# MLP up-projection: accumulation of the three high/low products in `gemm_c` and the evacuation of its PSUM result

A Trainium2 kernel in Tile, reviewed for correctness before it was run.

## The reference

~~~python
import jax, jax.numpy as jnp
from jax import lax
import numpy as np
D_MODEL = 2048
BATCH = 1
SEQ = 256
DEPTH = 2
N_A_LAYERS = DEPTH // 2
N_B_LAYERS = DEPTH - N_A_LAYERS
RWKV_HEAD_DIM = 64
RWKV_HEADS = D_MODEL // RWKV_HEAD_DIM
DECAY_LORA = max(32, int(round(1.8 * D_MODEL ** 0.5 / 32)) * 32)
AAA_LORA = max(32, int(round(1.8 * D_MODEL ** 0.5 / 32)) * 32)
GATE_LORA = max(32, int(round(0.6 * D_MODEL ** 0.8 / 32)) * 32)
N_MIX = 6
GN_EPS = 64e-5
L2_EPS = 1e-12
HEAD_DIM = 64
N_Q_HEADS = D_MODEL // HEAD_DIM
N_KV_HEADS = max(1, N_Q_HEADS // 8)
Q_PER_KV = N_Q_HEADS // N_KV_HEADS
WINDOW = 128
BLOCK = 128
ROPE_THETA = 10000.0
D_FF = 4 * D_MODEL
RMS_EPS = 1e-6
kernel_name = "yoco_rwkv7_swa_sink_hybrid"
def rms_norm(x, gain):
    xf = x.astype(jnp.float32)
    y = xf * lax.rsqrt(jnp.mean(xf * xf, axis=-1, keepdims=True) + RMS_EPS)
    return (y * gain.astype(jnp.float32)).astype(x.dtype)
def rope(x, pos):
    half = x.shape[-1] // 2
    inv_freq = jnp.power(ROPE_THETA, -jnp.arange(half, dtype=jnp.float32) / half)
    ang = pos.astype(jnp.float32)[:, None] * inv_freq[None, :]
    cos = jnp.cos(ang)[None, :, None, :]
    sin = jnp.sin(ang)[None, :, None, :]
    xf = x.astype(jnp.float32)
    x1, x2 = xf[..., :half], xf[..., half:]
    return jnp.concatenate([x1 * cos - x2 * sin, x2 * cos + x1 * sin], axis=-1).astype(x.dtype)
def squared_relu_mlp(xn, w_up, w_down):
    return jnp.square(jax.nn.relu(xn @ w_up)) @ w_down
def wkv7_scan(r, decay, k, v, a, b):
    bsz, _, h, n = r.shape
    def step(S, inp):
        r_t, w_t, k_t, v_t, a_t, b_t = inp
        sa = jnp.einsum('bhvk,bhk->bhv', S, a_t)
        S = S * w_t[:, :, None, :] + sa[..., None] * b_t[:, :, None, :] + v_t[..., None] * k_t[:, :, None, :]
        y_t = jnp.einsum('bhvk,bhk->bhv', S, r_t)
        return S, y_t
    xs = (jnp.moveaxis(r, 1, 0), jnp.moveaxis(decay, 1, 0), jnp.moveaxis(k, 1, 0),
          jnp.moveaxis(v, 1, 0), jnp.moveaxis(a, 1, 0), jnp.moveaxis(b, 1, 0))
    S0 = jnp.zeros((bsz, h, n, n), jnp.float32)
    _, y = lax.scan(step, S0, xs)
    return jnp.moveaxis(y, 0, 1)
def rwkv7_time_mix(xn, mix, w_rkv, w0, w1, w2, a0, a1, a2, g1, g2, k_k, k_a, r_k, ln_w, ln_b, w_out):
    bsz, t, c = xn.shape
    h, n = RWKV_HEADS, RWKV_HEAD_DIM
    f32 = jnp.float32
    xx = jnp.pad(xn[:, :-1], ((0, 0), (1, 0), (0, 0))) - xn
    lerp = lambda i: xn + xx * mix[i]
    r = lerp(0) @ w_rkv[0]
    k = lerp(1) @ w_rkv[1]
    v = lerp(2) @ w_rkv[2]
    w_log = -jax.nn.softplus(-(w0 + jnp.tanh(lerp(3) @ w1) @ w2).astype(f32)) - 0.5
    decay = jnp.exp(-jnp.exp(w_log))
    a = jax.nn.sigmoid((a0 + (lerp(4) @ a1) @ a2).astype(f32))
    g = jax.nn.sigmoid(lerp(5) @ g1) @ g2
    kk = (k * k_k).astype(f32).reshape(bsz, t, h, n)
    kk = kk / jnp.maximum(jnp.sqrt(jnp.sum(kk * kk, axis=-1, keepdims=True)), L2_EPS)
    k = k.astype(f32) * (1.0 + (a - 1.0) * k_a.astype(f32))
    rh = r.astype(f32).reshape(bsz, t, h, n)
    kh = k.reshape(bsz, t, h, n)
    vh = v.astype(f32).reshape(bsz, t, h, n)
    ah = a.reshape(bsz, t, h, n)
    y = wkv7_scan(rh, decay.reshape(bsz, t, h, n), kh, vh, -kk, kk * ah)
    mu = jnp.mean(y, axis=-1, keepdims=True)
    var = jnp.mean(jnp.square(y - mu), axis=-1, keepdims=True)
    y = (y - mu) * lax.rsqrt(var + GN_EPS)
    y = y * ln_w.astype(f32).reshape(h, n) + ln_b.astype(f32).reshape(h, n)
    y = y + jnp.sum(rh * kh * r_k.astype(f32), axis=-1, keepdims=True) * vh
    y = y.reshape(bsz, t, c).astype(xn.dtype)
    return (y * g) @ w_out
def banded_sink_attention(q, k, v, sinks):
    bsz, t, _, d = q.shape
    nb = t // BLOCK
    qb = q.reshape(bsz, nb, BLOCK, N_KV_HEADS, Q_PER_KV, d)
    kb = k.reshape(bsz, nb, BLOCK, N_KV_HEADS, d)
    vb = v.reshape(bsz, nb, BLOCK, N_KV_HEADS, d)
    padw = ((0, 0), (1, 0), (0, 0), (0, 0), (0, 0))
    k_band = jnp.concatenate([jnp.pad(kb[:, :-1], padw), kb], axis=2)
    v_band = jnp.concatenate([jnp.pad(vb[:, :-1], padw), vb], axis=2)
    s = jnp.einsum('bnqkgd,bnskd->bnkgqs', qb, k_band).astype(jnp.float32) * (d ** -0.5)
    qpos = jnp.arange(BLOCK)[:, None] + BLOCK
    kpos = jnp.arange(2 * BLOCK)[None, :]
    diff = qpos - kpos
    in_window = (diff >= 0) & (diff < WINDOW)
    not_pad = (jnp.arange(nb)[:, None, None] > 0) | (kpos[None] >= BLOCK)
    valid = in_window[None] & not_pad
    s = jnp.where(valid[None, :, None, None], s, -jnp.inf)
    sink = jnp.broadcast_to(
        sinks.astype(jnp.float32).reshape(N_KV_HEADS, Q_PER_KV)[None, None, :, :, None, None],
        s.shape[:-1] + (1,))
    p = jax.nn.softmax(jnp.concatenate([s, sink], axis=-1), axis=-1)[..., :-1]
    o = jnp.einsum('bnkgqs,bnskd->bnqkgd', p.astype(v.dtype), v_band)
    return o.reshape(bsz, t, N_Q_HEADS, d)
def swa_cross_layer(xn, k_shared, v_shared, pos, w_q, q_norm, sinks, w_o):
    bsz, t, _ = xn.shape
    q = (xn @ w_q).reshape(bsz, t, N_Q_HEADS, HEAD_DIM)
    q = rope(rms_norm(q, q_norm), pos)
    o = banded_sink_attention(q, k_shared, v_shared, sinks)
    return o.reshape(bsz, t, N_Q_HEADS * HEAD_DIM) @ w_o
def setup_inputs(seed: int = 0) -> dict:
    key = jax.random.key(seed)
    ks = list(jax.random.split(key, 40))
    f32 = jnp.float32
    nxt = lambda: ks.pop()
    nrm = lambda shape, scale: jax.random.normal(nxt(), shape, f32) * scale
    D, nA, nB = D_MODEL, N_A_LAYERS, N_B_LAYERS
    H, N = RWKV_HEADS, RWKV_HEAD_DIM
    return {
        "x": nrm((BATCH, SEQ, D), 1.0),
        "a_norm": 1.0 + nrm((nA, D), 0.02),
        "a_mix": jax.random.uniform(nxt(), (nA, N_MIX, D), f32),
        "a_w_rkv": nrm((nA, 3, D, D), D ** -0.5),
        "a_w0": jax.random.uniform(nxt(), (nA, D), f32, -6.0, 0.0),
        "a_w1": nrm((nA, D, DECAY_LORA), D ** -0.5),
        "a_w2": nrm((nA, DECAY_LORA, D), 0.1 * DECAY_LORA ** -0.5),
        "a_a0": nrm((nA, D), 0.5),
        "a_a1": nrm((nA, D, AAA_LORA), D ** -0.5),
        "a_a2": nrm((nA, AAA_LORA, D), 0.1 * AAA_LORA ** -0.5),
        "a_g1": nrm((nA, D, GATE_LORA), D ** -0.5),
        "a_g2": nrm((nA, GATE_LORA, D), GATE_LORA ** -0.5),
        "a_k_k": 0.85 + nrm((nA, D), 0.05),
        "a_k_a": 1.0 + nrm((nA, D), 0.05),
        "a_r_k": nrm((nA, H, N), 0.1),
        "a_ln_x_w": 1.0 + nrm((nA, D), 0.02),
        "a_ln_x_b": nrm((nA, D), 0.02),
        "a_w_out": nrm((nA, D, D), D ** -0.5),
        "mlp_norm": 1.0 + nrm((DEPTH, D), 0.02),
        "mlp_w_up": nrm((DEPTH, D, D_FF), D ** -0.5),
        "mlp_w_down": nrm((DEPTH, D_FF, D), D_FF ** -0.5),
        "kv_norm": 1.0 + nrm((D,), 0.02),
        "w_kv": nrm((D, 2 * N_KV_HEADS * HEAD_DIM), D ** -0.5),
        "k_norm": 1.0 + nrm((HEAD_DIM,), 0.02),
        "b_norm": 1.0 + nrm((nB, D), 0.02),
        "b_w_q": nrm((nB, D, N_Q_HEADS * HEAD_DIM), D ** -0.5),
        "b_q_norm": 1.0 + nrm((nB, HEAD_DIM), 0.02),
        "b_sinks": nrm((nB, N_Q_HEADS), 0.5),
        "b_w_o": nrm((nB, N_Q_HEADS * HEAD_DIM, D), (N_Q_HEADS * HEAD_DIM) ** -0.5),
    }
def reference(x, a_norm, a_mix, a_w_rkv, a_w0, a_w1, a_w2, a_a0, a_a1, a_a2, a_g1, a_g2,
              a_k_k, a_k_a, a_r_k, a_ln_x_w, a_ln_x_b, a_w_out,
              mlp_norm, mlp_w_up, mlp_w_down,
              kv_norm, w_kv, k_norm,
              b_norm, b_w_q, b_q_norm, b_sinks, b_w_o):
    bsz, t, _ = x.shape
    pos = jnp.arange(t, dtype=jnp.int32)
    h = x
    k_shared = None
    v_shared = None
    for layer in range(DEPTH):
        if layer < N_A_LAYERS:
            i = layer
            h = h + rwkv7_time_mix(rms_norm(h, a_norm[i]), a_mix[i], a_w_rkv[i], a_w0[i], a_w1[i], a_w2[i],
                                   a_a0[i], a_a1[i], a_a2[i], a_g1[i], a_g2[i], a_k_k[i], a_k_a[i],
                                   a_r_k[i], a_ln_x_w[i], a_ln_x_b[i], a_w_out[i])
        else:
            if layer == N_A_LAYERS:
                kv = rms_norm(h, kv_norm) @ w_kv
                k_s, v_s = jnp.split(kv, 2, axis=-1)
                k_shared = rope(rms_norm(k_s.reshape(bsz, t, N_KV_HEADS, HEAD_DIM), k_norm), pos)
                v_shared = v_s.reshape(bsz, t, N_KV_HEADS, HEAD_DIM)
            j = layer - N_A_LAYERS
            h = h + swa_cross_layer(rms_norm(h, b_norm[j]), k_shared, v_shared, pos,
                                    b_w_q[j], b_q_norm[j], b_sinks[j], b_w_o[j])
        h = h + squared_relu_mlp(rms_norm(h, mlp_norm[layer]), mlp_w_up[layer], mlp_w_down[layer])
    return h
_drawn_inputs = setup_inputs
def setup_inputs(seed=0):
    import zlib
    import numpy as np
    out = dict(_drawn_inputs(seed))
    spreads = {}
    factors = {'a_norm': 2.826,
     'a_w1': 8.0,
     'a_w2': 8.0,
     'a_k_k': 2.78,
     'a_ln_x_w': 5.281,
     'a_ln_x_b': 5.145,
     'kv_norm': 8.0,
     'k_norm': 8.0,
     'b_norm': 8.0,
     'b_q_norm': 8.0,
     'b_sinks': 64.0}
    for name, (base, spread) in spreads.items():
        noise = np.random.default_rng([zlib.crc32(name.encode()), seed]).standard_normal(out[name].shape)
        drawn = base * np.exp(spread * noise) if base else spread * noise
        out[name] = __import__('jax').numpy.asarray(drawn.astype(out[name].dtype))
    for name, factor in factors.items():
        out[name] = (out[name] * factor).astype(out[name].dtype)
    return out
~~~

## The kernel before

This version passed the check below.

Parts that the change does not touch are left out, as marked.

~~~python
import math
from collections import deque
from itertools import chain
from contextlib import ExitStack
import numpy as np
import concourse.bass as bass
import concourse.tile as tile
from concourse import mybir
F32 = mybir.dt.float32
F32R = mybir.dt.float32r
AF = mybir.ActivationFunctionType
ALU = mybir.AluOpType
AX = mybir.AxisListType
P = 128
T = 256
D = 2048
KT = D // P
NPAIR = 16
NCH = 4
FF = 8192
RMS_EPS = 1e-6
GN_EPS = 64e-5
EM = math.exp(-0.5)
NXA, NXB = 32, 16
F1 = (5.0, 0.7, 3.0, 2.5, 3.0)
FM = 1.4
FS = 1.3
SIDE = 0.6
LW = 17.0
LP = 4.5
M0 = 17
PH, PR = 6, (5, 8)
PG = 4
PB = dict(acc=2, ps=2, mg=2, y=1, gn=1)
WB = dict(rv=3, bt=2, st=2, sv=2, ta=2, sq=2, ei=2, nr=2, mk=1)
VECS = ["a_norm", "mix0", "mix1", "mix2", "mix3", "mix4", "mix5", "w0", "a0", "k_k", "k_a", "r_k",
        "ln_w", "ln_b", "mlp_norm0", "kv_norm", "b_norm", "mlp_norm1"]
VI = {n: i for i, n in enumerate(VECS)}
# ... lines 39 to 76 left out
CST, CAT = _consts()
# ... lines 78 to 84 left out
class K:
    def __init__(self, tc, d, out, stop=None, dbg=None):
        self.tc, self.nc, self.d, self.out, self.stop, self.dbg = tc, tc.nc, d, out, stop, dbg or {}
    def c(self, name):
        o, w = CAT[name]
        return self.cst[:, o:o + w]
    def c2(self, name):
        o, w = CAT2[name]
        return self.cst2[:, o:o + w]
    def vec(self, name, kt):
        i = VI[name] * KT + kt
        return self.par[:, i:i + 1]
    def xlt(self, name, dt=F32R, tag="xa"):
        shape = [P, 2, T] if dt == F32R else [P, 512]
        return self.xl.tile(shape, dt, tag=tag, bufs=NXA if tag == "xa" else NXB, name=name)
    def t2(self, tag, name):
        return self.wk.tile([P, 512], F32, tag=tag, bufs=WB[tag], name=name)
    def ps(self, name, tag="ps"):
        return self.pp.tile([P, 512], F32, tag=tag, bufs=PB[tag], name=name)
    def acc(self, name):
        self.nacc += 1
        return self.ps(name, self.acc_tags[self.nacc % len(self.acc_tags)])
    def split(self, raw, q, name):
        return self.high_low(raw[q // 2][:, (q % 2) * 512:(q % 2 + 1) * 512], name)
    def high_low(self, src, name):
        nc = self.nc
        k, n = src.shape
        wh = self.wsp.tile([P, 512], F32R, tag="wh", name=f"wh_{name}")[:k, :n]
        wl = self.wsp.tile([P, 512], F32R, tag="wl", name=f"wl_{name}")[:k, :n]
        nc.scalar.activation(wh, src, AF.Copy)
        nc.vector.tensor_tensor(wl, src, wh.bitcast(F32), ALU.subtract)
        return wh, wl
    def load(self, src, name):
        raws = []
        for a in range(0, src.shape[1], 1024):
            b = min(a + 1024, src.shape[1])
            raw = self.wraw.tile([P, 1024], F32, tag="raw", name=f"raw_{name}_{a}")
            self.nc.sync.dma_start(raw[:, :b - a], src[:, a:b])
            raws.append(raw)
        return raws
    def gemm_c(self, src, xt, name):
        nc = self.nc
        raw = self.load(src.rearrange("p k c -> p (k c)"), name)
        ps = self.acc(f"ps_{name}")
        for q in range(4):
            wh, wl = self.split(raw, q, f"{name}_{q}")
            for j in range(4):
                kt = 4 * q + j
                nc.tensor.matmul(ps, wh[:, j * P:(j + 1) * P], xt[kt].rearrange("p a t -> p (a t)"),
                                 start=(kt == 0), stop=False, skip_group_check=True)
                nc.tensor.matmul(ps[:, :T], wl[:, j * P:(j + 1) * P], xt[kt][:, 0, :],
                                 start=False, stop=(kt == KT - 1), skip_group_check=True)
        return ps
    def gemm_t(self, srcs, xt, name, evac):
        nc = self.nc
        pss = [self.acc(f"ps_{name}_{t}") for t in range(2)]
        nk = 4 * len(srcs)
        def part(t, kb, wh, wl):
            tt = slice(t * P, (t + 1) * P)
            nc.tensor.matmul(pss[t], xt[kb][:, 0, tt], wh, start=(kb == 0), stop=False)
            nc.tensor.matmul(pss[t], xt[kb][:, 1, tt], wh, start=False, stop=False)
            nc.tensor.matmul(pss[t], xt[kb][:, 0, tt], wl, start=False, stop=(kb == nk - 1))
        todo = []
        for g, src in enumerate(srcs):
            raw = self.load(src.rearrange("p k c -> p (k c)"), f"{name}_{g}")
            for q in range(4):
                kb = 4 * g + q
                todo.append((kb, *self.split(raw, q, f"{name}_{g}_{q}")))
                if kb != nk - 2:
                    with self.tc.manual_schedule(engines={mybir.EngineType.PE}):
                        for t in range(2):
                            for w in todo:
                                part(t, *w)
                    todo = []
        for t in range(2):
            evac(t, pss[t])
    def rsqrt(self, v, n, name):
        y = self.sm.tile([P, n], F32, tag=f"ry{n}", bufs=2, name=f"y_{name}")
        self.nc.gpsimd.tensor_tensor(y, v, self.mhalf[:, :n], ALU.pow)
        return y
    def rstd(self, h, name, vector=False):
        nc = self.nc
        ss = self.sm.tile([P, 2, 4], F32, tag="ss", name=f"ss_{name}")
        for t in range(2):
            for n in range(4):
                on_v = vector and n % 2 == 0
                if vector:
                    junk = self.t2("sv" if on_v else "ei", f"junk_{name}{t}{n}")
                else:
                    junk = self.sm.tile([P, 512], mybir.dt.bfloat16, tag="junk", name=f"junk_{name}{t}{n}")
                if on_v:
                    nc.vector.scalar_tensor_tensor(junk, h[t][n], 1.0, h[t][n], ALU.mult, ALU.mult,
                                                   accum_out=ss[:, t, n:n + 1])
                else:
                    nc.scalar.activation(junk, h[t][n], AF.Square, accum_out=ss[:, t, n:n + 1])
        v = self.sm.tile([P, 2], F32, tag="ssv", name=f"v_{name}")
        nc.vector.tensor_reduce(v, ss, AX.X, ALU.add)
        nc.vector.tensor_scalar(v, v, 1.0 / D, RMS_EPS, ALU.mult, ALU.add)
        return self.rsqrt(v, 2, name)
    def rstd_row(self, rs, name):
        nc = self.nc
        ps = self.ps(f"rb_{name}")
        for t in range(2):
            dg = self.sm.tile([P, P], F32, tag="dg", name=f"dg_{name}{t}")
            nc.vector.tensor_scalar(dg, self.c("ident"), rs[:, t:t + 1], None, ALU.mult)
            nc.tensor.matmul(ps[:, t * P:(t + 1) * P], self.ones, dg, start=True, stop=True)
        rb = self.sm.tile([P, T], F32, tag="rb", name=f"rbs_{name}")
        nc.scalar.activation(rb, ps[:, :T], AF.Copy)
        return rb
    def xT(self, h, gains, name, tags, banks=("ps",)):
        res = [[] for _ in gains]
        for g in range(KT // 2):
            self.xT_part(g, h, gains, name, tags, banks, res)
        return res
    def xT_part(self, g, h, gains, name, tags, banks, res):
# ... lines 200 to 206 left out
        for jj in range(2):
            kt = 2 * g + jj
            src = ps[:, jj * T:(jj + 1) * T]
            for i, gn in enumerate(gains):
                x = self.xlt(f"x_{name}{i}_{kt}", F32R, tags[i][kt // 8])
                nc.scalar.activation(x[:, 0, :], src, AF.Copy, scale=self.vec(gn, kt))
                nc.vector.scalar_tensor_tensor(x[:, 1, :], src, self.vec(gn, kt), x[:, 0, :].bitcast(F32),
                                               ALU.mult, ALU.subtract)
                res[i].append(x)
    def run(self):
        tc, nc, d = self.tc, self.nc, self.d
        with ExitStack() as es:
            self.cp = es.enter_context(tc.tile_pool(name="cp", bufs=1))
            self.xl = es.enter_context(tc.tile_pool(name="xl", bufs=1))
            self.wraw = es.enter_context(tc.tile_pool(name="wraw", bufs=4))
            self.wsp = es.enter_context(tc.tile_pool(name="wsp", bufs=3))
            self.cst = self.cp.tile([P, CST.shape[1]], F32, name="cst")
            self.par = self.cp.tile([P, len(VECS) * KT], F32, name="par")
            self.ones = self.cp.tile([P, P], F32, name="ones")
# ... lines 226 to 229 left out
            self.mhalf = self.cp.tile([P, 8], F32, name="mhalf")
            h = None
            nc.vector.memset(self.mhalf, -0.5)
            self.pp = es.enter_context(tc.tile_pool(name="pp", bufs=1, space=bass.MemoryType.PSUM))
            self.nacc = 0
            for stop, accs, part in (("rwkv", ("acc",), self.rwkv_in_order),
# ... lines 236 to 239 left out
                with tc.tile_pool(name=f"sm{stop}", bufs=1) as self.sm:
# ... lines 241 to 258 left out
    def fill(self, us):
        self.due = max(self.due, -2.0) + us
        while self.due > 0 and self.queue:
            c = next(self.queue[0], None)
            if c is None:
                self.queue.popleft()
            else:
                self.due -= c
                self.sdue += c
            while self.sdue > SIDE and self.side:
                self.side.popleft()()
                self.sdue -= SIDE
        if not self.queue:
            self.due = 0.0
    def drain(self, gen):
        for _ in gen:
            pass
    def product(self, src, xt, name, done, bank="acc"):
        nc = self.nc
        src = src.rearrange("p k c -> p (k c)")
        ps = self.ps(f"ps_{name}", bank)
        for q in range(4):
            if q % 2 == 0:
                raw = self.load(src[:, 512 * q:512 * q + 1024], f"{name}_{q}")
            wh, wl = self.split(raw, q % 2, f"{name}_{q}")
            for j in range(4):
                kt = 4 * q + j
                nc.tensor.matmul(ps, wh[:, j * P:(j + 1) * P], xt[kt].rearrange("p a t -> p (a t)"),
                                 start=(kt == 0), stop=False, skip_group_check=True)
                nc.tensor.matmul(ps[:, :T], wl[:, j * P:(j + 1) * P], xt[kt][:, 0, :],
                                 start=False, stop=(kt == KT - 1), skip_group_check=True)
                if kt == KT - 1:
                    done(ps)
                yield 0.32
    def rwkv(self):
        tc, nc, d = self.tc, self.nc, self.d
        with ExitStack() as es:
            wk = es.enter_context(tc.tile_pool(name="wk", bufs=1))
            dr = es.enter_context(tc.tile_pool(name="dr", bufs=1, space=bass.MemoryType.DRAM))
# ... lines 298 to 300 left out
            self.sp = [dr.tile([2, P, S1W - T], F32, name=f"sp{c}") for c in range(NPAIR // 2)]
            self.za = [dr.tile([64, 32, 64], F32, name=f"za{i}") for i in range(2)]
            self.zx = [dr.tile([4, 32, 32, 64], F32, name=f"zx{i}") for i in range(2)]
            hv = self.cp.tile([P, 4 * KT], F32, name="hv")
            def pv(name):
                i = VI[name] * KT
                return self.par[:, i:i + KT]
            nc.vector.tensor_scalar(hv[:, 0:16], pv("w0"), 0.5, None, ALU.mult)
            nc.vector.tensor_scalar(hv[:, 16:32], pv("a0"), 0.5, None, ALU.mult)
            nc.vector.tensor_scalar(hv[:, 32:48], pv("k_a"), 0.5, None, ALU.mult)
            nc.vector.tensor_scalar(hv[:, 48:64], pv("k_a"), -0.5, 1.0, ALU.mult, ALU.add)
            self.hv = hv
            self.bones = self.cp.tile([P, P], F32R, name="bones")
            nc.vector.tensor_copy(self.bones, self.c("bones"))
            x = self.load_h0
            rs = self.rstd(x, "x", True)
            xn = [None] * KT
            banks = ("acc", "acc", "mg", "mg", "ps", "ps", "y", "gn")
            xps = []
            for g in range(KT // 2):
                if g % 2 == 0:
                    for t in range(2):
                        if t == 0:
                            nc.vector.tensor_scalar(x[t][g // 2], x[t][g // 2], rs[:, t:t + 1], None, ALU.mult)
                        else:
                            nc.scalar.activation(x[t][g // 2], x[t][g // 2], AF.Copy, scale=rs[:, t:t + 1])
                ps = self.ps(f"xT{g}", banks[g])
                for jj in range(2):
# ... lines 329 to 333 left out
            def lerp(i, kt, dst):
                nc.vector.scalar_tensor_tensor(dst, xn[kt][:, T:], self.vec(f"mix{i}", kt), xn[kt][:, :T],
                                               ALU.mult, ALU.add)
            def lerp_pool(i, kt, dst):
                nc.scalar.activation(dst, xn[kt][:, T:], AF.Copy, scale=self.vec(f"mix{i}", kt))
                nc.gpsimd.tensor_tensor(dst, dst, xn[kt][:, :T], ALU.add)
            def lerp_hl(i, nm, kt, f):
                lf = wk.tile([P, T], F32, tag="lf", bufs=2, name=f"lf{nm}{kt}")
                f(i, kt, lf)
                o = self.xlt(f"l{nm}{kt}")
                nc.scalar.activation(o[:, 0, :], lf, AF.Copy)
                nc.vector.tensor_tensor(o[:, 1, :], lf, o[:, 0, :].bitcast(F32), ALU.subtract)
                return o
            def key_done(s):
                ks = self.t2("rv", f"k_{s}").rearrange("p (j t) -> p j t", j=2)
                return ks, [lambda ps, j=j: self.join(ks[:, j], ps, f"k{2 * s + j}") for j in range(2)]
            xk = [None] * KT
            kss = {}
            first = []
# ... lines 353 to 356 left out
            for q in range(4):
                with tc.high_priority(offset=0):
                    for kt in range(4 * q, 4 * q + 4):
                        xn[kt] = self.xlt(f"xn{kt}", F32, "xb")
                        src = xps[kt // 2][:, (kt % 2) * T:(kt % 2 + 1) * T]
                        nc.scalar.activation(xn[kt][:, :T], src, AF.Copy, scale=self.vec("a_norm", kt))
                        nc.gpsimd.tensor_tensor(xn[kt][:, T + 1:], xn[kt][:, :T - 1], xn[kt][:, 1:T], ALU.subtract)
                        nc.gpsimd.tensor_scalar(xn[kt][:, T:T + 1], xn[kt][:, 0:1], -1.0, None, ALU.mult)
# ... lines 365 to 392 left out
            self.hwa = [wk.tile([96, 2, T], F32R, name=f"hwa{i}") for i in range(2)]
# ... lines 394 to 409 left out
            def g_lora():
# ... lines 411 to 415 left out
                self.sg = [wk.tile([P, 2, T], F32R, name=f"sg{i}") for i in range(2)]
# ... lines 417 to 593 left out
    def join(self, dst, ps, name):
        nc = self.nc
        lo = self.wk.tile([P, T], F32, tag="lo", bufs=1, name=f"lo_{name}")
# ... lines 597 to 600 left out
    def key_low(self, p):
        nc, d, wk = self.nc, self.d, self.wk
        J = range(2)
        pd = wk.tile([P, 2, NCH, 65], F32, tag="pd", bufs=1, name=f"pd{p}")
        nc.gpsimd.memset(pd[:, :, :, 0:1], 0.0)
        ta = self.pair2("ta", f"ta{p}")
        raw = self.wraw.tile([P, 1024], F32, tag="raw", name=f"raw_wa{p}")[:96, :512]
# ... lines 608 to 624 left out
    def key_norm(self, p, k, side):
        nc = self.nc
        J = range(2)
# ... lines 628 to 637 left out
        v8 = self.sm.tile([P, 8], F32, tag="v8", bufs=2, name=f"v8_{p}")
        nc.vector.tensor_scalar(v8, pn[:, :8], 1e-24, None, ALU.max)
        rn = self.rsqrt(v8, 8, f"kn{p}")
        R = self.t2("nr", f"R{p}").rearrange("p (a h e) -> p a h e", a=4, h=2)
        nc.scalar.activation(R.rearrange("p a h e -> p (a h) e"), rn.unsqueeze(2).broadcast_to([P, 8, 64]), AF.Copy,
                             scale=-1.0)
        S1 = [self.wk.tile([P, S1W], F32, tag="S1", bufs=2, name=f"S1_{p + j}") for j in J]
        V = [s1_views(x) for x in S1]
# ... lines 646 to 657 left out
    def key_mid(self, p, k, side):
        nc = self.nc
        J = range(2)
# ... lines 661 to 678 left out
    def key_high(self, p, V, ats):
        nc, wk = self.nc, self.wk
        H = [slice(0, 64), slice(64, 128)]
        for j in range(2):
            q = p + j
            _, A, BK, _, _, _ = V[j]
            ps = self.ps(f"at{q}", ("y", "gn")[j]).rearrange("p (c t) -> p c t", t=64)[:, :NCH]
            for c in range(NCH):
                for h in range(2):
                    nc.tensor.matmul(ps[H[h], c, :], BK[H[h], c, h, :], A[H[h], c, :], start=True, stop=True)
            AT = wk.tile([P, NCH, 64], F32, tag="t1", bufs=10, name=f"AT{q}")
            nc.vector.tensor_tensor(AT, ps, self.c("strict").unsqueeze(1).broadcast_to([P, NCH, 64]), ALU.mult)
# ... lines 691 to 696 left out
    def substitute(self, g):
# ... lines 698 to 708 left out
        for t in range(1, 16):
            q = pr[:, :t * t].rearrange("p (j s) -> p j s", j=t)
            nc.vector.tensor_tensor(q, U[:, :t, :t], At[:, :t, t].unsqueeze(1).broadcast_to([P, t, t]), ALU.mult)
            nc.vector.tensor_reduce(U[:, :t, t], q, AX.X, ALU.add)
        nc.vector.tensor_copy(V, U.rearrange("p s t -> p t s"))
        for b in range(4):
            nc.sync.dma_start(zx[b, :, :, sub[b]].rearrange("r q t -> q r t"),
                              iv[1][blk[b]].rearrange("p (r t) -> p r t", t=16))
    def merges(self, c, ats):
        nc = self.nc
        H = [slice(0, 64), slice(64, 128)]
        lo, hi = [[slice(64 * h + a, 64 * h + a + 32) for h in range(2)] for a in (0, 32)]
        A, B = slice(0, 32), slice(32, 64)
# ... lines 722 to 727 left out
        X, XT = two(tx, "X"), two(ty, "XT")
        for a, x in enumerate((X, XT)):
            z = self.zx[g % 2][:, 16 * a:16 * a + 16].rearrange("b s (h j) t -> h b s (j t)", h=2)
            for h in range(2):
# ... lines 732 to 738 left out
        def mm(nm, po, k, L, m, R, n):
            ps = self.ps(f"{nm}{c}", "mg").rearrange("p (i c t) -> p i c t", i=2, c=NCH)
            for i in range(2):
                for j in range(NCH):
                    for h in range(2):
                        nc.tensor.matmul(ps[po[h], i, j, n], L[i][k[h], j, m], R[k[h], i, j, n], start=True, stop=True)
            return ps
        def each(x):
            return [x[:, i] for i in range(2)]
        X = X[1]
        Q, Qv = two("sv", "Q")
        nc.scalar.activation(Qv, mm("p16_", H, H, each(off), full, X, full), AF.Copy)
        yield 1.3
        ps = mm("x16_", lo, lo, each(XT[1]), A, Qv, A)
        ps2 = mm("xt16_", H, H, each(Qv), full, XT[1], full)
        for h in range(2):
            nc.vector.tensor_tensor(X[lo[h], :, :, A], ps[lo[h], :, :, A], X[lo[h], :, :, A], ALU.add)
        nc.vector.tensor_tensor(XT[1], ps2, XT[1], ALU.add)
        yield 2.0
        ps = mm("p32_", hi, lo, at, B, X, A)
        Qv = two("sv", "Q32")[1]
        for h in range(2):
            nc.scalar.activation(Qv[hi[h], :, :, A], ps[hi[h], :, :, A], AF.Copy)
        yield 0.7
        ps = mm("xt32_", lo, hi, each(Qv), A, XT[1], B)
        nc.scalar.activation(XT[1][lo[0], :, :, B], ps[lo[0], :, :, B], AF.Copy)
        nc.vector.tensor_copy(XT[1][lo[1], :, :, B], ps[lo[1], :, :, B])
        nc.sync.dma_start(self.sp[c][:, :, S1W - 2 * T:].rearrange("i p t -> p i t"),
                          XT[0].rearrange("p (i t) -> p i t", i=2))
        yield 0.7
    def prep_load(self, p):
        S1 = self.wk.tile([P, S1W], F32, tag="S1", bufs=2, name=f"S1b_{p}")
        self.nc.sync.dma_start(S1[:, T:], self.sp[p // 2][p % 2])
        return {"S1": S1}
    def prep(self, p, rv, st):
# ... lines 774 to 776 left out
        RA = S1[:, :2 * T].rearrange("p (a c t) -> p c a t", a=2, c=NCH)
        H = [slice(0, 64), slice(64, 128)]
        r, v = rv[:, :T], rv[:, T:]
        nc.vector.tensor_tensor(R, self.c4(r), E[:, :, 1:], ALU.mult)
        SC = [[None] * NCH for _ in range(2)]
        msc = self.c("msc")
        pss = [self.ps(f"sc{p}{h}").rearrange("p (c t) -> p c t", c=NCH) for h in range(2)]
        for c in range(NCH):
            for h in range(2):
                nc.tensor.matmul(pss[h][:, c, :], BK[H[h], c].rearrange("p a t -> p (a t)"), RA[H[h], c],
                                 start=True, stop=True)
        for a in (0, 2):
            for h in range(2):
                x = wk.tile([P, 2, P], F32, tag="t1", bufs=10, name=f"SC{p}{h}{a}")
# ... lines 791 to 796 left out
        ST = self.t2("st", f"ST{p}").rearrange("p (c h t) -> p c h t", c=NCH, h=2)
        SV = self.t2("sv", f"SV{p}").rearrange("p (c h t) -> p c h t", c=NCH, h=2)
        BT = self.t2("bt", f"BT{p}").rearrange("p (h c t) -> p h c t", c=NCH, h=2)
# ... lines 800 to 805 left out
        for h in range(2):
            nc.scalar.activation(ST[kr[h], :, h, :], pss[h][kr[h], 4:8, :], AF.Copy)
            nc.scalar.activation(BT[:, h], pss[h][:, :4, :], AF.Copy)
            nc.gpsimd.tensor_copy(SV[kr[h], :, h, :], ST[kr[h], :, h, :])
        st.update(R=R, E=E, XT=XT, SC=SC, ST=ST, SV=SV, BT=BT)
        yield 0.9
    def bonus(self, p, rv, st):
# ... lines 813 to 819 left out
        bh = self.wk.tile([P, 2, T], F32R, tag="nr", bufs=WB["nr"], name=f"bh{p}")
# ... lines 821 to 826 left out
    def chain(self, p, st, hop):
        nc, wk = self.nc, self.wk
        H = [slice(0, 64), slice(64, 128)]
        kr = [H[1], H[0]]
        R, E, XT, SC, ST, SV, BT = (st[n] for n in ("R", "E", "XT", "SC", "ST", "SV", "BT"))
        yps = self.ps(f"y{p}", "y")
        for c in range(NCH):
            first = c == 0
            g = self.ps(f"g{p}{c}", "mg")
            for h in range(2):
                if first:
                    nc.tensor.matmul(g[H[h], :64], SC[h][c][kr[h], 64:], SV[kr[h], c, h, :], start=True, stop=True)
                else:
                    nc.tensor.matmul(g[H[h], :64], SC[h][c][:, 64:], SV[:, c, h, :], start=True, stop=True)
            G = wk.tile([P, 64], F32, tag="G", bufs=2, name=f"G{p}{c}")
            nc.vector.tensor_copy(G, g[:, :64])
            ys = [yps[H[h], c * 64:(c + 1) * 64] for h in range(2)]
            if not first:
                for h in range(2):
                    nc.tensor.matmul(ys[h], R[H[h], c, :], SV[H[h], c, h, :], start=True, stop=False)
            hop()
            sap = self.ps(f"sa{p}{c}", "mg")
            for h in range(2):
                nc.tensor.matmul(sap[H[h], :64], XT[H[h], c, :], G[H[h]], start=True, stop=True)
            nc.vector.tensor_copy(ST[H[0], c, 0, :], sap[H[0], :64])
            nc.vector.tensor_copy(ST[H[1], c, 1, :], sap[H[1], :64])
            hop()
            if c < NCH - 1:
                sp = self.ps(f"sp{p}{c}", "mg")
                for h in range(2):
                    nc.tensor.matmul(sp[H[h], :64], BT[:, h, c, :], ST[:, c, h, :], start=True, stop=True)
                for h in range(2):
                    eC = E[H[h], c, 64:65]
# ... lines 860 to 862 left out
                    else:
                        nc.vector.scalar_tensor_tensor(Sn, sp[H[h], :64], eC, Se[H[h]], ALU.mult, ALU.add)
                if c < NCH - 2:
                    Se = wk.tile([P, 64], F32, tag="Se", bufs=2, name=f"Se{p}{c}")
                    for h in range(2):
                        nc.gpsimd.tensor_scalar(Se[H[h]], SV[H[h], c + 1, h, :], E[H[h], c + 1, 64:65], None, ALU.mult)
            for h in range(2):
                nc.tensor.matmul(ys[h], SC[h][c][:, :64], ST[:, c, h, :], start=first, stop=True)
            if c < NCH - 1:
                hop()
        return yps
    def post(self, p, yps, ob):
        nc, wk = self.nc, self.wk
        y3 = self.c4(yps[:, :T])
        mu = wk.tile([P, NCH], F32, tag="mu", name=f"mu{p}")
        nc.vector.tensor_reduce(mu, y3, AX.X, ALU.add)
        nc.vector.tensor_scalar(mu, mu, 1.0 / 64, None, ALU.mult)
        ya = self.t2("ta", f"y{p}").rearrange("p (a c t) -> p a c t", a=2, c=NCH)
        yc, ysq = ya[:, 0], ya[:, 1]
        nc.vector.tensor_tensor(yc, y3, mu.unsqueeze(2).broadcast_to([P, NCH, 64]), ALU.subtract)
        nc.gpsimd.tensor_tensor(ysq, yc, yc, ALU.mult)
        var = wk.tile([P, NCH], F32, tag="var", name=f"var{p}")
        nc.vector.tensor_reduce(var, ysq, AX.X, ALU.add)
        nc.vector.tensor_scalar(var, var, 1.0 / 64, GN_EPS, ALU.mult, ALU.add)
        ry = self.rsqrt(var, NCH, f"gn{p}")
        nc.vector.tensor_tensor(yc, yc, ry.unsqueeze(2).broadcast_to([P, NCH, 64]), ALU.mult)
        return yc, ob
    def post_pe(self, p, post, zs):
        nc = self.nc
        raw = self.load(self.d["g2"][p].rearrange("p a c -> p (a c)"), f"g2_{p}")[0][:, :2 * P]
        lg = self.high_low(raw, f"g2_{p}")
        yield 0.0
        yc, ob = post
        H = [slice(0, 64), slice(64, 128)]
        o, bv = ob[:, :T], ob[:, T:]
        ps = self.ps(f"yt{p}", "gn")
        yt, gp = ps[:, :T], ps[:, T:]
        for j in range(2):
            self.three(gp, [x[:, j * P:j * P + P] for x in lg], [x[:, j] for x in self.sg], j == 0, j == 1)
        for c in range(NCH):
            for h in range(2):
                nc.tensor.matmul(yt[H[h], c * 64:(c + 1) * 64], yc[H[h], c, :], self.c("ident")[H[h], H[h]],
                                 start=True, stop=True)
        nc.scalar.activation(o, yt, AF.Identity, bias=self.vec("ln_b", p), scale=self.vec("ln_w", p))
        nc.gpsimd.tensor_tensor(o, o, bv, ALU.add)
        nc.vector.tensor_tensor(o, gp, o, ALU.mult)
        zt = self.xlt(f"z_{p}", F32R, "xb")
        nc.scalar.activation(zt[:, 0, :], o, AF.Copy)
        nc.vector.tensor_tensor(zt[:, 1, :], o, zt[:, 0, :].bitcast(F32), ALU.subtract)
        zs.append(zt)
        yield 1.8
    def mlp(self, h, layer, xtag, htag):
        tc, nc, d = self.tc, self.nc, self.d
        with ExitStack() as es:
            mp = es.enter_context(tc.tile_pool(name=f"mlp{layer}", bufs=3))
            xt = self.xt0[0] if layer == 0 else self.xT(h, ["mlp_norm1"], "m1", [(xtag, xtag)])[0]
            rb = self.rstd_row(self.rstd(h, f"m{layer}"), f"m{layer}")
            for c in range(4):
                hid = []
                for f in range(16):
                    ff = 16 * c + f
                    ps = self.gemm_c(d["up"][layer, ff], xt, f"u{layer}_{ff}")
                    u = mp.tile([P, T], F32, tag="u", name=f"u{layer}_{ff}")
                    w = mp.tile([P, T], F32, tag="w", name=f"w{layer}_{ff}")
                    nc.scalar.activation(u, ps[:, T:], AF.Copy)
                    nc.vector.tensor_tensor(u, ps[:, :T], u, ALU.add)
                    nc.vector.scalar_tensor_tensor(u, u, 0.0, rb, ALU.max, ALU.mult)
                    nc.scalar.activation(w, u, AF.Square)
                    hx = self.xlt(f"h{layer}_{ff}", F32R, htag)
                    nc.scalar.activation(hx[:, 0, :], w, AF.Copy)
                    nc.gpsimd.tensor_tensor(hx[:, 1, :], w, hx[:, 0, :].bitcast(F32), ALU.subtract)
                    hid.append(hx)
                for n in range(4):
                    def evac(t, ps, n=n):
                        nc.vector.tensor_tensor(h[t][n], h[t][n], ps, ALU.add)
                    self.gemm_t([d["down"][layer, 4 * c + g, n] for g in range(4)], hid, f"d{layer}_{c}{n}", evac)
        return h
    def attention(self, h):
        tc, nc, d = self.tc, self.nc, self.d
        with ExitStack() as es:
            ap = es.enter_context(tc.tile_pool(name="ap", bufs=1))
            a2 = es.enter_context(tc.tile_pool(name="a2", bufs=2))
            self.cst2 = ap.tile([P, CST2.shape[1]], F32, name="cst2")
            nc.scalar.dma_start(self.cst2, d["cst2"])
            self.rowv = ap.tile([P, 160], F32, name="rowv")
            nc.scalar.dma_start(self.rowv, d["rowv"])
            xkv, xq = self.xT(h, ["kv_norm", "b_norm"], "a", [("xa", "xa"), ("xa", "xb")], ("ps", "ps", "y", "gn"))
            rs = self.rstd(h, "a")
            tabs = {}
            for nm, o in (("k", 0), ("q", 64)):
                g = self.rowv[:, o:o + 64]
                for t in range(2):
                    cs = self.c2("cos")[:, t * 32:(t + 1) * 32]
                    sn = self.c2("sin")[:, t * 32:(t + 1) * 32]
                    tb = ap.tile([P, 2, 64], F32, name=f"tab_{nm}{t}")
                    nc.vector.tensor_tensor(tb[:, 0, 0:32], cs, g[:, 0:32], ALU.mult)
                    nc.vector.tensor_tensor(tb[:, 0, 32:], cs, g[:, 32:], ALU.mult)
                    nc.vector.scalar_tensor_tensor(tb[:, 1, 0:32], sn, -1.0, g[:, 32:], ALU.mult, ALU.mult)
                    nc.vector.tensor_tensor(tb[:, 1, 32:], sn, g[:, 0:32], ALU.mult)
                    tabs[nm, t] = tb
            def norm_rope(src, nh, t, nm, dst, name):
                sq = a2.tile([P, 512], F32, tag="sq", name=f"sq_{name}")[:, :nh * 64]
                s3 = src.rearrange("p (h e) -> p h e", e=64)
                nc.scalar.activation(sq, src, AF.Square)
                v = self.sm.tile([P, nh], F32, tag=f"qv{nh}", bufs=2, name=f"qv_{name}")
                q3 = sq.rearrange("p (h e) -> p h e", e=64)
                nc.vector.tensor_reduce(v, q3, AX.X, ALU.add)
                nc.vector.tensor_scalar(v, v, 1.0 / 64, RMS_EPS, ALU.mult, ALU.add)
                y = self.rsqrt(v, nh, name).unsqueeze(2).broadcast_to([P, nh, 64])
                tb = tabs[nm, t]
                for o in (0, 32):
                    nc.vector.tensor_tensor(q3[:, :, o:o + 32], s3[:, :, 32 - o:64 - o],
                                            tb[:, 1, o:o + 32].unsqueeze(1).broadcast_to([P, nh, 32]), ALU.mult)
                nc.vector.tensor_tensor(s3, s3, tb[:, 0, :].unsqueeze(1).broadcast_to([P, nh, 64]), ALU.mult)
                nc.vector.tensor_tensor(s3, s3, q3, ALU.add)
                for x in dst:
                    nc.vector.tensor_tensor(x, s3, y, ALU.mult)
            vs = [ap.tile([P, T], F32, name=f"v_{t}") for t in range(2)]
            kT = [ap.tile([P, T], F32, name=f"kT_{g}") for g in range(4)]
            def kv_evac(t, ps):
                kv = a2.tile([P, 512], F32, tag="q", name=f"k_{t}")
                k = kv[:, :T]
                nc.scalar.activation(k, ps[:, :T], AF.Copy, scale=rs[:, t:t + 1])
                nc.scalar.activation(vs[t], ps[:, T:], AF.Copy, scale=rs[:, t:t + 1])
                kd = a2.tile([P, 4, 2, 64], F32, tag="qr", name=f"kd_{t}")
                norm_rope(k, 4, t, "k", [kd[:, :, 0, :], kd[:, :, 1, :]], f"k{t}")
# ... lines 989 to 991 left out
                for g in range(4):
                    nc.scalar.activation(kT[g][:, t * P:(t + 1) * P], ps[:, g * P:(g + 1) * P], AF.Copy)
            self.gemm_t([d["wkv"][g, 0] for g in range(4)], xkv, "kv", kv_evac)
            oT = []
            qTs = []
            def project(n):
                qT = a2.tile([P, 4, T], F32, tag="qT", bufs=3, name=f"qT{n}")
                def q_evac(t, ps):
                    q = a2.tile([P, 512], F32, tag="q", name=f"q{n}{t}")
                    with tc.high_priority():
                        nc.scalar.activation(q, ps, AF.Copy, scale=rs[:, t:t + 1])
                    qr = a2.tile([P, 512], F32, tag="qr", name=f"qr{n}{t}")
                    norm_rope(q, 8, t, "q", [qr.rearrange("p (h e) -> p h e", e=64)], f"q{n}{t}")
                    ps = self.ps(f"qT{n}{t}", "y")
                    for j in range(4):
                        nc.tensor.transpose(ps[:, j * P:(j + 1) * P], qr[:, j * P:(j + 1) * P], self.c("ident"))
                    nc.scalar.activation(qT[:, :, t * P:(t + 1) * P], ps.rearrange("p (j t) -> p j t", j=4), AF.Copy)
                self.gemm_t([d["wq"][g, n] for g in range(4)], xq, f"q{n}", q_evac)
                qTs.append(qT)
            def attend(n):
                for j in range(4):
# ... lines 1013 to 1015 left out
                    hr = [slice(0, 64), slice(64, 128)]
                    for o, v, i, st, sp in ((0, 0, 0, True, True), (P, 0, 1, True, False), (P, 1, 2, False, True)):
                        for hh in range(2):
                            nc.tensor.matmul(ops[hr[hh], o:o + P], vv[v], pts[hh][:, i * P:(i + 1) * P],
                                             start=st, stop=sp)
                    x = self.xlt(f"o_{n}{j}", F32R, "xa")
                    nc.scalar.activation(x[:, 0, :], ops[:, :T], AF.Copy)
                    nc.vector.tensor_tensor(x[:, 1, :], ops[:, :T], x[:, 0, :].bitcast(F32), ALU.subtract)
                    oT.append(x)
# ... lines 1025 to 1035 left out
            for n in range(4):
                def evac(t, ps, n=n):
                    nc.vector.tensor_tensor(h[t][n], h[t][n], ps, ALU.add)
                if n < 2:
                    for t in range(2):
# ... lines 1041 to 1045 left out
    def softmax(self, a2, qT, kT, a, bank):
        nc = self.nc
        sl = (slice(0, P), slice(P, 384))
        mx, ng, den, es = (self.sm.tile([P, 2, 2], F32, tag=n, bufs=2, name=f"{n}{a}")
# ... lines 1050 to 1053 left out
        for i in range(2):
            hr = slice(64 * i, 64 * i + 64)
            ps = self.ps(f"s{a + i}")
            nc.tensor.matmul(ps[:, :P], qT[hr, :P], kT[hr, :P], start=True, stop=True)
            nc.tensor.matmul(ps[:, P:3 * P], qT[hr, P:], kT[hr], start=True, stop=True)
            s = a2.tile([P, 384], F32, tag="s", bufs=4, name=f"s{a + i}")
            for t in range(2):
                nc.vector.tensor_tensor_reduce(s[:, sl[t]], ps[:, sl[t]], am[:, sl[t]], 0.125, sink[:, i:i + 1],
                                               ALU.add, ALU.max, mx[:, i, t:t + 1])
            ss.append(s)
        nc.vector.tensor_scalar(ng, mx, -1.0, None, ALU.mult)
# ... lines 1065 to 1069 left out
        nc.scalar.activation(es, es, AF.Exp)
        nc.vector.tensor_tensor(den, den, es, ALU.add)
        nc.vector.reciprocal(den, den)
        res = []
        for i in range(2):
# ... lines 1075 to 1079 left out
            r = a2.tile([P, 384], F32, tag="pt", bufs=4, name=f"pts{a + i}")
            nc.scalar.activation(r, pt[:, :384], AF.Copy)
            res.append(r)
        return res
def _layout(i):
# ... lines 1085 to 1089 left out
    r = {"x": ac(a["x"].reshape(T, D)), "cst": CST, "cst2": CST2}
    r["par"] = ac(np.stack(vec).reshape(len(VECS), KT, P).transpose(2, 0, 1).reshape(P, -1))
    row = np.concatenate([a["k_norm"], a["b_q_norm"][0], a["b_sinks"][0]])
    r["rowv"] = ac(np.broadcast_to(row, (P, row.size)))
    for n, k in (("w1", "a_w1"), ("a1", "a_a1"), ("g1", "a_g1")):
        w = a[k][0]
        r[n] = ac(w.reshape(KT, P, -1).transpose(1, 0, 2))
    wa = np.stack([a["a_w2"][0], a["a_a2"][0]])
    r["wa2"] = ac(wa.reshape(2, 96, KT, P).transpose(2, 1, 0, 3))
    r["g2"] = ac(a["a_g2"][0].reshape(2, P, KT, P).transpose(2, 1, 0, 3))
    def cols(w):
        n, k, m = w.shape
        return ac(w.reshape(n, KT, P, m // P, P).transpose(0, 3, 2, 1, 4))
    def rows(w):
        k, m = w.shape[-2:]
# ... lines 1105 to 1113 left out
def build(arrays, stop=None):
    import concourse.bacc as bacc
    nc = bacc.Bacc("TRN2", target_bir_lowering=False, num_devices=1)
    d = {n: nc.dram_tensor(f"in_{n}", list(a.shape), F32, kind="ExternalInput").ap() for n, a in arrays.items()}
    out = nc.dram_tensor("out_0", (T, D), F32, kind="ExternalOutput").ap()
    with tile.TileContext(nc, schedule_with_timeline_sim=True) as tc:
        K(tc, d, out, stop).run()
    return nc
# ... lines 1122 to 1128 left out
~~~

## The change

The up-projection of both MLP layers multiplies split weights by split activations in F32R and keeps three products: high by high, high by low, and low by high. `gemm_c` used to put the product with the low activations in the second half of the PSUM bank, and the MLP added the two halves afterwards. The new version accumulates all three products in the first 256 columns of the bank. The MLP can then apply ReLU and the row scale straight from PSUM in one vector instruction, which saves a scalar copy and a vector add per block of 128 hidden features.

~~~diff
--- before.py
+++ after.py
@@ -129,12 +129,12 @@
         for q in range(4):
             wh, wl = self.split(raw, q, f"{name}_{q}")
             for j in range(4):
                 kt = 4 * q + j
-                nc.tensor.matmul(ps, wh[:, j * P:(j + 1) * P], xt[kt].rearrange("p a t -> p (a t)"),
-                                 start=(kt == 0), stop=False, skip_group_check=True)
-                nc.tensor.matmul(ps[:, :T], wl[:, j * P:(j + 1) * P], xt[kt][:, 0, :],
-                                 start=False, stop=(kt == KT - 1), skip_group_check=True)
+                w = [x[:, j * P:(j + 1) * P] for x in (wh, wl)]
+                for n, (a, b) in enumerate(((0, 0), (0, 1), (1, 0))):
+                    nc.tensor.matmul(ps[:, :T], w[a], xt[kt][:, b, :],
+                                     start=(kt == 0 and n == 0), stop=(kt == KT - 1 and n == 2))
         return ps
     def gemm_t(self, srcs, xt, name, evac):
         nc = self.nc
         pss = [self.acc(f"ps_{name}_{t}") for t in range(2)]
@@ -923,11 +923,9 @@
                     ff = 16 * c + f
                     ps = self.gemm_c(d["up"][layer, ff], xt, f"u{layer}_{ff}")
                     u = mp.tile([P, T], F32, tag="u", name=f"u{layer}_{ff}")
                     w = mp.tile([P, T], F32, tag="w", name=f"w{layer}_{ff}")
-                    nc.scalar.activation(u, ps[:, T:], AF.Copy)
-                    nc.vector.tensor_tensor(u, ps[:, :T], u, ALU.add)
-                    nc.vector.scalar_tensor_tensor(u, u, 0.0, rb, ALU.max, ALU.mult)
+                    nc.vector.scalar_tensor_tensor(u, ps[:, :T], 0.0, rb, ALU.max, ALU.mult)
                     nc.scalar.activation(w, u, AF.Square)
                     hx = self.xlt(f"h{layer}_{ff}", F32R, htag)
                     nc.scalar.activation(hx[:, 0, :], w, AF.Copy)
                     nc.gpsimd.tensor_tensor(hx[:, 1, :], w, hx[:, 0, :].bitcast(F32), ALU.subtract)
~~~

## The check

The check is the build for the chip, then a run in the instruction-level simulator with its race detector on. The run must end, and the outputs must be finite and agree with the reference within bounds. The ways it can end:

A. it passes
B. a data race: two accesses to the same memory (SBUF, PSUM or DRAM) that nothing orders, a PSUM bank conflict among them
C. a semaphore race: a wait that different increments can meet, or an increment or clear that is not ordered with a wait and can change what the wait sees
D. deadlock or hang: instructions wait on each other for ever, whether the build finds the cycle, the simulator stops, or the run times out
E. NaN or inf turns up in an output or on the way
F. wrong values: finite, but they differ from the reference by more than the check allows
G. a read of memory that was never written or still holds another tile's data, or an access out of bounds
H. the build refuses the kernel: no space, an operand or instruction that the hardware rules do not allow, or a check of the builder such as low-precision accumulation
I. the chip stops the program with an error

## The review, before the run

**Accumulation flags.** Each `gemm_c` call issues 4 × 4 × 3 = 48 matmuls, all to `ps[:, :T]`. `start=(kt == 0 and n == 0)` holds only for the first, and `stop=(kt == KT - 1 and n == 2)` only for the last. On the chip, as the Trainium skill's "PSUM — Partial Sum Buffer" page states, the starting matmul clears the bank's written-bits over the quadrants it touches. A second start inside the group would therefore lose sums, and there is none here. With M = 128 the group covers all four quadrants. The first matmul overwrites columns 0..255 and the other 47 add.

**Group check.** `skip_group_check=True` is gone. It was set when a 512-column start was mixed with 256-column continuations. Every matmul now names the same region, with one start and one stop. `gemm_t` already runs the same three-product pattern without the skip, on banks from the same `self.acc` rotation. It runs there after the old skipped groups, so stale group state from `product` or an earlier tile did not trip it.

**Products.** `w[0]` is `wh` and `w[1]` is `wl`. `xt[kt][:, 0, :]` is the high part and `[:, 1, :]` the low part, both written in `xT_part`. The pairs (0,0), (0,1), (1,0) give wh·xh, wh·xl and wl·xh. These are the terms the old code formed, since its 512-column matmul gave wh·xh and wh·xl side by side. No term is dropped or doubled.

**Shapes and dtypes.** The stationary operand is [128,128] F32R, the moving operand [128,256] F32R and the output [128,256] F32, which is half of one bank. The loop names `n`, `a`, `b` and `w` shadow nothing that is used later in `gemm_c`.

**The unwritten half.** `ps[:, T:]` is now never written, so any remaining reader would meet NaN or foreign bytes. In the MLP the reader `nc.scalar.activation(u, ps[:, T:], AF.Copy)` has been removed, and the new instruction reads `ps[:, :T]` only. The other two-half reader, `join`, is handed to a `done` callback. `product` supplies that callback's bank, and `product` still writes both halves. The only visible call of `gemm_c` is in `mlp`. A call in the omitted RWKV lines would break, and this place deserves the least trust. RWKV's visible projections use the `product` generator.

**Evacuation.** `scalar_tensor_tensor(u, ps[:, :T], 0.0, rb, ALU.max, ALU.mult)` computes max(ps, 0)·rb, the old formula without the add. It has one PSUM input and one SBUF input, both [128,256] and starting at partition 0. `xT_part` and `chain` use the same form. `rb` is written before the loop by `rstd_row`.

**Ordering and slots.** The matmuls on one PSUM range are chained as overlapping writes. The vector read waits for the last of them, and the bank's next tile waits for that read. All of these dependences come from the tile framework. There is now one reader of the bank instead of two. `wh` and `wl` keep 3 slots each and are first written in code order. Each extra matmul reads a split that is already live, so no new circular wait appears. `u` and `w` keep three buffers, and `hx` keeps its tag and count.

**Run length.** Matmuls per call go from 32 to 48, or 6144 instead of 4096 over 128 calls. The streamed columns stay the same: 16 × (512 + 256) = 16 × 3 × 256. A time-out is unlikely.

**Numerics.** Only the order of fp32 additions changes: 48 additions into one accumulator against 32 and 16 into two, then one add. The low terms are small corrections, so the extra rounding is near 1e-7 of the running sum. Attention scores are large here because `k_norm` and `b_q_norm` are scaled by 8. Even so, every `gemm_t`, including the q and kv projections, already accumulates this way and passed.

Chances: A 93%, B 0.5%, C 0.3%, D 1%, E 0.7%, F 1.5%, G 1.5%, H 1.3%, I 0.2%.

Forecast: A.

## The result

The version passed the check. It also gave the right result on a Trainium2 chip.

## An earlier try

An earlier version of this change read memory that it had not written, or went out of bounds:

~~~text
RuntimeError: Attempt to read data for psum tensor ps_k0_231 (id: 9) accessed memory that's potentially conflicting with
  - xT0_147 (line 103, 
~~~

From that version to this one:

~~~diff
--- before.py
+++ after.py
@@ -125,21 +125,21 @@
     def gemm_c(self, src, xt, name):
         nc = self.nc
         raw = self.load(src.rearrange("p k c -> p (k c)"), name)
         ps = self.acc(f"ps_{name}")
         for q in range(4):
             wh, wl = self.split(raw, q, f"{name}_{q}")
             for j in range(4):
                 kt = 4 * q + j
                 w = [x[:, j * P:(j + 1) * P] for x in (wh, wl)]
-                for i, (a, b) in enumerate(((0, 0), (0, 1), (1, 0))):
+                for n, (a, b) in enumerate(((0, 0), (0, 1), (1, 0))):
                     nc.tensor.matmul(ps[:, :T], w[a], xt[kt][:, b, :],
-                                     start=(kt == 0 and i == 0), stop=(kt == KT - 1 and i == 2))
+                                     start=(kt == 0 and n == 0), stop=(kt == KT - 1 and n == 2))
         return ps
     def gemm_t(self, srcs, xt, name, evac):
         nc = self.nc
         pss = [self.acc(f"ps_{name}_{t}") for t in range(2)]
         nk = 4 * len(srcs)
         def part(t, kb, wh, wl):
             tt = slice(t * P, (t + 1) * P)
             nc.tensor.matmul(pss[t], xt[kb][:, 0, tt], wh, start=(kb == 0), stop=False)
             nc.tensor.matmul(pss[t], xt[kb][:, 1, tt], wh, start=False, stop=False)
@@ -277,22 +277,22 @@
         nc = self.nc
         src = src.rearrange("p k c -> p (k c)")
         ps = self.ps(f"ps_{name}", bank)
         for q in range(4):
             if q % 2 == 0:
                 raw = self.load(src[:, 512 * q:512 * q + 1024], f"{name}_{q}")
             wh, wl = self.split(raw, q % 2, f"{name}_{q}")
             for j in range(4):
                 kt = 4 * q + j
-                w = [x[:, j * P:(j + 1) * P] for x in (wh, wl)]
-                for i, (a, b) in enumerate(((0, 0), (0, 1), (1, 0))):
-                    nc.tensor.matmul(ps[:, :T], w[a], xt[kt][:, b, :],
-                                     start=(kt == 0 and i == 0), stop=(kt == KT - 1 and i == 2))
+                nc.tensor.matmul(ps, wh[:, j * P:(j + 1) * P], xt[kt].rearrange("p a t -> p (a t)"),
+                                 start=(kt == 0), stop=False, skip_group_check=True)
+                nc.tensor.matmul(ps[:, :T], wl[:, j * P:(j + 1) * P], xt[kt][:, 0, :],
+                                 start=False, stop=(kt == KT - 1), skip_group_check=True)
                 if kt == KT - 1:
                     done(ps)
                 yield 0.32
     def rwkv(self):
         tc, nc, d = self.tc, self.nc, self.d
         with ExitStack() as es:
             wk = es.enter_context(tc.tile_pool(name="wk", bufs=1))
             dr = es.enter_context(tc.tile_pool(name="dr", bufs=1, space=bass.MemoryType.DRAM))
             self.wk = wk
~~~

## Which parts matter

Each of these was run through the same check:

- the change without its part at lines 133 to 136 (from `nc.tensor.matmul(ps, wh[:, j * P:(j + 1) * P], xt[kt].rearrange("p a t`) of the kernel before: passed the check
- the change without its part at lines 927 to 929 (from `nc.scalar.activation(u, ps[:, T:], AF.Copy)`) of the kernel before: read memory that it had not written, or went out of bounds ("RuntimeError: Attempt to read data for psum tensor ps_u0_0_8958 (id: 453) accessed memory that's potentially conflicting with /   - ps_wo3_0_8683 (line 103, ")

## Why

**The half that is no longer written.** After the change, `gemm_c` writes only `ps[:, :T]`, which is columns 0..255 of the bank. Columns 256..511 keep whatever the slot's previous tile left, so no reader of this result may touch them. The MLP now reads it in one instruction, `nc.vector.scalar_tensor_tensor(u, ps[:, :T], 0.0, rb, ALU.max, ALU.mult)`, which stays inside the written half.

The run with the old lines 927 to 929 kept shows how tight this pairing is. There `nc.scalar.activation(u, ps[:, T:], AF.Copy)` still reads the upper half. The simulator refuses the read of `ps_u0_0_8958` as "potentially conflicting with" `ps_wo3_0_8683`. The name of that earlier tile fits `ps_wo{n}_{t}` in `out_part`, whose two results each fill a bank.

**The other producer.** The earlier try changed `product` in the same way, and a read of `ps_k0_231` was refused against `xT0_147`. The names fit `ps_{name}` in `product` and the transposes made with `self.ps(f"xT{g}", banks[g])`. The first of them, `xT0`, takes `banks[0]`, which is "acc", also the default bank of `product`.

The key path hands the bank to `self.join(ks[:, j], ps, ...)`. The lines of `join` that read it are left out, but its `lo` tile fits a reader of both halves. The present version restores the 512-column matmul in `product`, so that path writes both halves again. The other edit between the two versions renames `i` to `n` in `gemm_c`. That has no effect on the matmuls and did not cure anything.

**Other callers of `gemm_c`.** Only the call in `mlp` is visible. A left-out caller that read the upper half should have met the same refusal. The pass therefore speaks against one.

**Accumulation flags.** One group has 16 × 3 = 48 matmuls on the same 256 columns. `start=(kt == 0 and n == 0)` is true once, and `stop=(kt == KT - 1 and n == 2)` is true once. With `start=(kt == 0)` alone, three matmuls would start the group. By the Trainium skill's page "PSUM — Partial Sum Buffer", a starting matmul overwrites its output, so the first two products of `kt` 0 would be lost (not run). Every matmul names the same region, and the version passed with the group check on.

**Order.** The 48 writes overlap and stay in program order on the tensor engine. The vector read depends on the last of them, and the slot's next tile depends on that read. The framework adds these waits, and the race detector found nothing.

**What the evidence does not settle.** The run with the old `gemm_c` and the new MLP lines passed. There the wide matmul puts wh·xl in columns 256..511, and nobody reads them. The up-projection then lacks its high-by-low product, yet the outputs stay within bounds.

The check therefore cannot tell whether that product is summed in the new version. Only the code shows it: the pairs `((0, 0), (0, 1), (1, 0))` name wh·xh, wh·xl and wl·xh. No run isolates the wl·xh term, the removal of `skip_group_check`, or any gain in time.

## On a chip

The version also gave the right result on a Trainium2 chip, so the pass carried over; speed is not shown. The skill's PSUM page states that bytes a starting matmul does not write keep their old data and stay readable by the vector and scalar engines. A leftover read of the upper half, which the simulator refuses, could therefore give wrong numbers on a chip without any error (not run).

## The review in hindsight

The forecast was right. The deciding step is the paragraph on the unwritten half. It stated that "any remaining reader would meet NaN or foreign bytes", found the MLP's reader removed, and set `join` aside because "`product` still writes both halves". The earlier try and the run that kept the old MLP lines confirm both points: each failed on such a read, against an earlier tile's bytes.

The review also named the left-out callers of `gemm_c` as the least trusted place, which was a fair limit on what could be read. Its tracing of the three products is correct. That tracing carries more weight than the pass does, since a run whose MLP ignored wh·xl passed as well.

## What to carry to other kernels

When a producer is narrowed to part of a PSUM bank, list every reader of its result and change producer and readers together; the bytes outside the new range belong to an earlier tile or were never written. Where two producers share the same two-half layout, check each one's readers separately before changing it. A pass within bounds need not show that a small correction term is still summed: here a run without one such term passed, so trace the terms in the code.
